# A change to a kernel

A Trainium2 kernel in raw Bass. Each change is traced through the code before it is run; then its result is given, and at the end why.

## The inputs

From the reference program:

~~~python
D_MODEL = 1024
BATCH = 1
SEQ = 512
DEPTH = 2
N_META = 16
N_MIXERS = 3
CHUNK = 64
LEAD_PAD = (-N_META) % CHUNK
RMS_EPS = 1e-6
D_FF = 4 * D_MODEL
GDN_QK_HEADS = 8
GDN_V_HEADS = 16
GDN_HEAD_DIM = 128
GDN_CONV = 4
GDN_QK_DIM = GDN_QK_HEADS * GDN_HEAD_DIM
GDN_V_DIM = GDN_V_HEADS * GDN_HEAD_DIM
GDN_CONV_DIM = 2 * GDN_QK_DIM + GDN_V_DIM
GDN_IN = GDN_CONV_DIM + GDN_V_DIM + 2 * GDN_V_HEADS
MLSTM_HEADS = 8
MLSTM_QK_DIM = D_MODEL // 2
MLSTM_V_DIM = D_MODEL
MLSTM_DQK = MLSTM_QK_DIM // MLSTM_HEADS
MLSTM_DV = MLSTM_V_DIM // MLSTM_HEADS
MLSTM_IN = 2 * MLSTM_QK_DIM + 2 * MLSTM_V_DIM + 2 * MLSTM_HEADS
GATE_SOFTCAP = 15.0
MLA_HEADS = 16
MLA_NOPE = 64
MLA_ROPE = 32
MLA_QK = MLA_NOPE + MLA_ROPE
MLA_V = 64
MLA_Q_RANK = 384
MLA_KV_RANK = 256
MLA_IN = MLA_Q_RANK + MLA_KV_RANK + MLA_ROPE
ROPE_THETA = 10000.0
Q_BLOCK = 128
N_GDN_LAYERS = len(range(0, DEPTH, N_MIXERS))
N_MLSTM_LAYERS = len(range(1, DEPTH, N_MIXERS))
DEPTH_2 = 1
CTX_LEN = 256
def setup_inputs(seed=0):
    out = dict(first_inputs(seed))
    for name, value in second_inputs(seed + 1).items():
        if name != "x":
            out[name + "_2"] = value
    return out
def setup_inputs(seed=0):
    import zlib
    import numpy as np
    out = dict(_drawn_inputs(seed))
    spreads = {}
    factors = {'gdn_norm': 3.801,
     'mlstm_norm': 8.0,
     'ctx_2': 5.472,
     'c_ctx_2': 8.0,
     'b_mod_2': 3.922,
     'norm1_g_2': 8.0,
     'norm2_g_2': 22.69,
     'ret_log_rate_2': 32.576,
     'ret_gn_g_2': 25.42,
     'q_norm_g_2': 8.0,
     'k_norm_g_2': 8.0,
     'final_norm_g_2': 7.536}
    for name, (base, spread) in spreads.items():
        noise = np.random.default_rng([zlib.crc32(name.encode()), seed]).standard_normal(out[name].shape)
        drawn = base * np.exp(spread * noise) if base else spread * noise
        out[name] = jnp.asarray(drawn.astype(out[name].dtype))
    for name, factor in factors.items():
        out[name] = (out[name] * factor).astype(out[name].dtype)
    return out
~~~

## The kernel

This version passes the check below. Parts that the changes do not touch are left out, as marked.

~~~python
from contextlib import ExitStack
import numpy as np
import concourse.bass as bass
from concourse import mybir
F32 = mybir.dt.float32
F32R = mybir.dt.float32r
U32 = mybir.dt.uint32
ALU = mybir.AluOpType
ACT = mybir.ActivationFunctionType
P = 128
D = 1024
KT = D // P
N_META, SEQ, CTX = 16, 512, 256
T = N_META + SEQ
EPS = 1e-6
# ... lines 16 to 20 left out
BLK = 16
# ... lines 22 to 24 left out
X_ROWS = 8 * N_BLK
# ... lines 26 to 28 left out
MH, MDK = 8, 64
GATE_CAP = 15.0
RH = 4
AH, AKV, AHD = 8, 2, 64
KEYS = SEQ + CTX
HB_COLS = 256
# ... lines 35 to 38 left out
HB_GDN_OUT = HB_GDN_IN + N_GDN_IN
N_Z = 8
HB_MLP0 = HB_GDN_OUT + 2 * N_Z
ONE_RAW, ONE_RAW_END = HB_GDN_OUT, HB_GDN_OUT + N_Z + 2
# ... lines 43 to 46 left out
HB_MLP1 = HB_MLS_OUT + 4
HB_B2_IN = HB_MLP1 + 32
N_B2_IN = 2816 // HB_COLS
HB_B2_OUT = HB_B2_IN + N_B2_IN
# ... lines 51 to 56 stand in the diff
for _name, _n in [("attn_norm0", 8), ("attn_norm1", 8), ("ffn_norm0", 8), ("ffn_norm1", 8), ("conv", 128),
                  ("gdn_norm", 1), ("mls_norm", 8), ("a_log", 1), ("dt_bias", 1), ("gate_bias", 1),
                  ("norm1_g", 8), ("norm2_g", 8), ("final_g", 8), ("ret_gn", 4), ("qk_norm", 6),
                  ("b_mod", 48), ("ret_rate", 8), ("l2_gain", 16)]:
    _param(_name, _n)
N_PARAMS = sum(w for _, w in PARAMS.values())
# ... lines 63 to 67 left out
SB_CONST = SB_H + KT * T * 4
CONST_BYTES = 5376
SB_XA = SB_CONST + CONST_BYTES
X_BYTES = KT * T * 4
SB_XB = SB_XA + 2 * X_BYTES
SB_G = SB_XB + 2 * X_BYTES
SB_END = 229368
class HalfBlock:
    def __init__(self, first, i=0, step=0):
        assert step % 2 == 0
        self.index = first + i * step if step else first
        self.turn = first // 2 + i * (step // 2) if step else first // 2
        self.slot = first % 2
        self.first, self.fixed = first, step == 0
        self.raw_slot = 1 if self.fixed and ONE_RAW <= first < ONE_RAW_END else self.slot
    def after(self, n):
        out = HalfBlock(self.first + n)
        if not self.fixed:
            out.index, out.turn = self.index + n, self.turn - self.first // 2 + (self.first + n) // 2
            out.fixed = False
        return out
    def exists(self):
        return not self.fixed or self.first < N_HB
def build_program(nc, A, out):
    with ExitStack() as ctx:
        sems = {}
        def S(name):
            if name not in sems:
                sems[name] = ctx.enter_context(nc.semaphore(name))
            return sems[name]
# ... lines 98 to 100 left out
        class Region:
            def __init__(self, start, end):
                self.next, self.end = start, end
            def take(self, name, shape, dt=F32):
                t = at(name, shape, self.next, dt)
                self.next += -(-int(np.prod(shape[1:])) * 4 // 32) * 32
                assert self.next <= self.end, (name, self.next - self.end)
                return t
# ... lines 109 to 113 left out
        ident = con.take("ident", [P, P])
# ... lines 115 to 119 left out
        head_stat = con.take("head_stat", [P, 96])
        head_one = con.take("head_one", [P, 16], F32R)
        head_st = [head_one[:, 8 * c:8 * c + 8] for c in range(2)]
        xa_hi = at("xa_hi", [P, KT, T], SB_XA, F32R)
        xa_lo = at("xa_lo", [P, KT, T], SB_XA + X_BYTES, F32R)
        xb_hi = at("xb_hi", [P, KT, T], SB_XB, F32R)
        xb_lo = at("xb_lo", [P, KT, T], SB_XB + X_BYTES, F32R)
        ps = ctx.enter_context(nc.psum_tensor("ps", [P, 8, 512], F32))
        def prm(name, i=None):
            a, n = PARAMS[name]
            return par[:, a:a + n] if i is None else par[:, a + i:a + i + 1]
        def prm_dyn(name, i):
            return par[:, bass.ds(i + PARAMS[name][0], 1)]
# ... lines 133 to 202 left out
        FULL = [(0, 0, T // 2), (1, T // 2, T // 2)]
        LATE = [(0, N_META, SEQ)]
        SH = (SEQ + 4) // 2
        SHIFTED = [(0, N_META - 4, SH), (1, N_META - 4 + SH, SH)]
        SHIFT_COLS = slice(N_META - 4, N_META)
        IN_ALL = (2 + 2 + 3 + 2 + 6) * 16
# ... lines 209 to 211 left out
        def pair(c, pieces):
            n = pieces[0][2]
            return ps[:, 2 * c:2 * c + len(pieces), 0:n]
# ... lines 215 to 220 left out
        def pe_hb(pe, hb, xhi, xlo, pieces, evac, tile, tiles=2, per_k=None, extra=None, at_=0, step=2, between=None, during=None, freed=None):
# ... lines 222 to 244 left out
        def act_split(act, hb):
            if not hb.exists():
                return
            act.wait_ge(S(f"w_raw{hb.slot}"), hb.turn * 16 + 16)
            if not (hb.fixed and hb.first < 2):
                act.wait_ge(S("tiles_done"), hb.index * 2 - 2)
            act.activation(whi[:, hb.slot], raw[:, hb.raw_slot], ACT.Copy).then_inc(S("w_hi"), 1)
        def dve_split(dve, hb):
            if not hb.exists():
                return
            dve.wait_ge(S("w_hi"), hb.index + 1)
            dve.tensor_tensor(wlo[:, hb.slot], raw[:, hb.raw_slot], whi[:, hb.slot].bitcast(F32),
                              ALU.subtract).then_inc(S("w_lo"), 1)
# ... lines 258 to 265 left out
        def pe_norm_sums(pe, turn, pieces, sq=n_sq, bank=7):
# ... lines 267 to 275 left out
        def pe_norm_rows(pe, turn, pieces, to=6):
# ... lines 277 to 282 left out
        def pe_norm(pe, turn, pieces, sq=n_sq, to=6):
            pe_norm_sums(pe, turn, pieces, sq, bank=4)
            pe_norm_rows(pe, turn, pieces, to)
        def pool_norm(pool, turn, pieces, sq=n_sq):
            for k in range(1, accumulated(turn) + 1):
                pool.wait_ge(S("norm_sq"), turn * KT + k + 1)
                if k > 1:
                    pool.wait_ge(S("norm_acc"), acc_before(turn) + k - 1)
                pool.tensor_tensor(flat(sq[:, 0], pieces), flat(sq[:, 0], pieces), flat(sq[:, k], pieces), ALU.add)\
                    .then_inc(S("norm_acc"), 1)
# ... lines 293 to 308 left out
        def act_norm(act, turn, use, y, pieces, dst=None, beside=None):
            hi = (dst or (xa_hi, xa_lo))[0]
# ... lines 311 to 329 left out
        def dve_norm(dve, turn, use, y_turn, src, pieces, gain, shift=None, dst=None, at_=6, split=None):
            hi, lo = dst or (xa_hi, xa_lo)
# ... lines 332 to 354 left out
        def pe_head_sums(pe, base, i, first, n, sq, buf, pieces, heads=1):
# ... lines 356 to 361 left out
        def pe_headnorm(pe, turn, base, n, sq, roots, pieces, heads=1, bufs=2, sums=True):
# ... lines 363 to 374 left out
            _, hi, lo = roots
# ... lines 376 to 385 left out
        def act_head_squares(act, base, n, src, first, sq, pieces, bufs=2):
            with act.Fori(0, n // bufs) as i:
                for c in range(bufs):
                    if bufs != n:
                        fixed_wait(act)
                        act.wait_ge(S("head_sums"), i * bufs + (base + c + 1 - bufs))
                    act.activation(flat(sq[:, c], pieces), flat(src[:, bass.ds(i * bufs + (first + c), 1)].rearrange("p a t -> p (a t)"), pieces),
                                   ACT.Square).then_inc(S("head_sq"), 1)
        def act_headnorm(act, turn, base, n, roots, pieces, heads=1):
            rows = n * heads
            act.wait_ge(S("head_rows"), turn + 1)
            for to in roots[:2]:
                act.activation(cols(to[0:rows], pieces), ps[0:rows, 6:6 + len(pieces), 0:pieces[0][2]], ACT.Sqrt).then_inc(S("head_rstd"), 1)
            with act.Fori(0, n // 2) as i:
                for c in range(2):
                    fixed_wait(act)
                    act.wait_ge(S("head_all"), i * 2 + (base + c + 1))
                    row = ident[0:rows, bass.ds(i * (2 * heads) + c * heads, heads)]
                    to = head_st[c][0:rows, 0:1]
                    if heads > 1:
                        to = hn_st[c][0:rows].rearrange("p (y t) -> p y t", y=heads)
                        row = row[:, :, None].to_broadcast([rows, heads, P // heads])
                    act.activation(to, row, ACT.Copy)\
                        .then_inc(S("head_st"), 1)
        def dve_headnorm(dve, turn, base, n, roots, src, first, pieces, mean, gain, heads=1, split=None):
            chunks, size = token_chunks(pieces)
            x = head_stat[0:size, 0:n * len(chunks) * heads]
            dve.wait_ge(S("head_sums"), base + n)
            dve.tensor_scalar(x, ps[0:size, 4, 0:n * len(chunks) * heads], mean, EPS, ALU.mult, ALU.add).then_inc(S("head_inv"), 1)
            dve.wait_ge(S("head_inv"), 2 * turn + 1)
            dve.reciprocal(x, x).then_inc(S("head_inv"), 1)
            if split:
                dve_split(dve, split)
            root_, hi, lo = (flat(x[0:n * heads], pieces) for x in roots)
            dve.wait_ge(S("head_rstd"), 2 * turn + 2)
            dve.tensor_tensor(lo, root_, hi.bitcast(F32), ALU.subtract).then_inc(S("head_lo"), 1)
            with dve.Fori(0, n // 2) as i:
                for c in range(2):
                    dve.wait_ge(S("head_all"), i * 2 + (base + c + 3))
                    x = cols(src[:, bass.ds(i * 2 + (first + c), 1)].rearrange("p a t -> p (a t)"), pieces)
                    dve.scalar_tensor_tensor(x, x, gain(i * 2 + c), ps[:, 4 + 2 * c:4 + 2 * c + len(pieces), 0:pieces[0][2]],
                                             ALU.mult, ALU.mult).then_inc(S("head_out"), 1)
# ... lines 428 to 444 left out
        def pe_two_layers(pe, base, first, groups, pieces, norm, peel=False, sums=None, squared=None, up=None):
            def group(i, hb, start=False):
                for j in range(4):
                    opening = dict(between=lambda: pe_norm_sums(pe, sums, pieces),
                                   during=((1, KT // 2), lambda: pe_norm_rows(pe, sums, pieces))) if start and j == 0 else {}
# ... lines 450 to 503 left out
        def dve_two_layers(dve, base, first, groups, pieces, scale=None, beside=None, rows=None, scaled=None, biased=False):
# ... lines 505 to 508 left out
            def group(i, hb, last=False):
# ... lines 510 to 538 left out
                for j in range(4):
                    dve_down(dve, "two_ev", hb.after(4 + j), j, pieces, scale, scaled=scaled if last else None,
                             split=not (last and j == 3 and scaled is None))
# ... lines 542 to 566 left out
        def pe_gdn_in(pe):
            pe.sem_inc(S("head_all"), 2)
# ... lines 569 to 575 left out
            pe_hb(pe, gdn_hb(0, 0), xa_hi, xa_lo, FULL, "conv_x", 0, between=lambda: pe_norm_sums(pe, 0, FULL),
                  during=((1, KT // 2), lambda: pe_norm_rows(pe, 0, FULL)))
# ... lines 578 to 621 left out
            dve.sem_inc(S("head_out"), 2)
            dve.wait_ge(S("head_sums"), 16)
            dve.tensor_scalar(x, ps[0:size, 4, 0:16 * len(chunks)], 1.0, EPS, ALU.mult, ALU.add).then_inc(S("head_inv"), 1)
            dve.wait_ge(S("head_inv"), 1)
            dve.reciprocal(x, x).then_inc(S("head_inv"), 1)
        def dve_l2_low(dve):
            root_, hi, lo = (x[0:16] for x in l2_roots)
            dve.wait_ge(S("head_rstd"), 2)
            dve.tensor_tensor(lo, root_, hi.bitcast(F32), ALU.subtract).then_inc(S("head_lo"), 1)
# ... lines 631 to 808 left out
        def pe_gdn(pe, join):
# ... lines 810 to 851 left out
            def half(t):
# ... lines 853 to 885 left out
                def freed(x):
# ... lines 887 to 972 left out
            for g, (hi, lo) in enumerate(((xa_hi, xa_lo), (xb_hi, xb_lo))):
                for j in range(4):
                    first = g == 0 and j == 0
                    pe_hb(pe, HalfBlock(HB_GDN_OUT + N_Z + 4 * g + j), hi, lo, FULL, "two_ev", 2 * KT + 8 * g + 2 * j,
                          per_k=("two_lo", KT * g + 2) if j == 0 else None, freed=evicted if first else None,
                          between=last_sums if first else None, during=((1, 5), last_roots_rows) if first else None)
            pe.sem_inc(S("head_all"), 16)
# ... lines 980 to 1080 left out
        def dve_gdn(dve):
# ... lines 1082 to 1104 left out
            def merge(s, b, wait, step):
                def part(at_):
# ... lines 1107 to 1110 left out
                between = g_P1[0:X_ROWS, b * s * s:(b + 1) * s * s].rearrange("p (i j) -> p i j", i=s)
                left, right, to = ((part(s), part((BLK + 1) * s), between), (part(0), between, part(s)))[step // 2]
# ... lines 1113 to 1359 left out
            act.sem_inc(S("head_sq"), 16)
            act.sem_inc(S("head_rows"), 1)
# ... lines 1362 to 1377 left out
        def dve_gdn_out(dve):
# ... lines 1379 to 1383 left out
            def low(t):
                hi, lo = (xa_hi, xa_lo) if t < KT else (xb_hi, xb_lo)
# ... lines 1386 to 1394 left out
            dve.sem_inc(S("head_out"), 16)
            dve.sem_inc(S("head_lo"), 1)
# ... lines 1397 to 1442 left out
            pe_hb(pe, HalfBlock(HB_MLS_GATES), xa_hi, xa_lo, FULL, "in_ev", 0, tiles=1, per_k=("norm_lo", 2 * KT), at_=4)
# ... lines 1444 to 1777 left out
            act.sem_inc(S("head_sq"), 8)
            act.sem_inc(S("head_st"), 8)
# ... lines 1780 to 1789 left out
        def dve_mls_out(dve):
            dve.sem_inc(S("out_ev"), 2)
            dve.sem_inc(S("head_out"), 8)
            dve.wait_ge(S("head_sums"), 40)
# ... lines 1794 to 1796 left out
            ins.then_inc(S("head_inv"), 1)
            dve.wait_ge(S("head_inv"), 5)
            dve.reciprocal(head_stat[0:CH, 0:8 * NCH], head_stat[0:CH, 0:8 * NCH]).then_inc(S("head_inv"), 1)
            root_, hi, lo = (x[0:8] for x in mh_roots)
            dve.wait_ge(S("head_rstd"), 6)
            dve.tensor_tensor(lo, root_, hi.bitcast(F32), ALU.subtract).then_inc(S("head_lo"), 1)
            dve.wait_ge(S("c_og"), NCH)
            def gated(t):
                dve.wait_ge(S("head_all"), 32 + 2 + t + 1)
                if t >= 2:
                    dve.wait_ge(S("gated_lo"), t - 1)
                dve.tensor_tensor(flat(mh_y[:, t % 2], LATE), ml[:, 8 + t, N_META:T], ps[:, 4 + t % 4, 0:SEQ], ALU.mult).then_inc(S("gated_y"), 1)
            def low(t):
                dve.wait_ge(S("gated_hi"), t + 1)
                dve.scalar_tensor_tensor(flat(xb_lo[:, t], LATE), flat(mh_y[:, t % 2], LATE), prm("mls_norm", t), flat(xb_hi[:, t], LATE).bitcast(F32),
                                         ALU.mult, ALU.subtract).then_inc(S("gated_lo"), 1)
# ... lines 1813 to 1817 left out
            for j in range(4):
                dve_down(dve, "out_ev", HalfBlock(HB_MLS_OUT + j), j, LATE, scaled=(3, lambda k: prm("ffn_norm1", k)))
        def pe_mls_out(pe):
            for j in range(4):
                pe_hb(pe, HalfBlock(HB_MLS_OUT + j), xb_hi, xb_lo, LATE, "out_ev", 2 * j, per_k=("gated_lo", 0) if j == 0 else None)
        TOK = [(0, 0, SEQ)]
        CTXP = [(0, 0, CTX)]
        b2_r = Region(SB_G, SB_END)
        b_rope = b2_r.take("b_rope", [P, 4, SEQ])
# ... lines 1827 to 1832 stand in the diff
        b_ctx_at = b2_r.next
        b_ctx = b2_r.take("b_ctx", [P, KT, CTX])
        b_mod = b2_r.take("b_mod", [P, MOD_GROUPS, 12])
        b_modc = b2_r.take("b_modc", [P, MOD_GROUPS, 4])
        mod_r = b2_r.take("mod_r", [P, 16])
        b_gain = b2_r.take("b_gain", [P, 3, KT])
        bc_r = Region(b_ctx_at, b_ctx_at + KT * CTX * 4)
# ... lines 1840 to 1844 left out
        b_half = bc_r.take("b_half", [P, 2])
# ... lines 1846 to 1850 left out
        ctx_sq = at("ctx_sq", [P, KT, CTX], SB_G + (KT + 6) * T * 4)
        bc_hi = at("bc_hi", [P, KT, CTX], SB_XB, F32R)
        bc_lo = at("bc_lo", [P, KT, CTX], SB_XB + KT * CTX * 4, F32R)
        bt_r = Region(SB_XB + 2 * KT * CTX * 4, SB_G)
        b_tau = bt_r.take("b_tau", [P, 2, SEQ + 3 * P])
        b_perm = bt_r.take("b_perm", [P, 2, P])
        r_qd = [[bt_r.take(f"r_qd{x}{d}", [P, SEQ]) for d in range(2)] for x in range(2)]
        b2_y = at("b2_y", [P, 2, 2 * SH], bt_r.next - 4 * SEQ * 4)
        r_w = [at(f"r_w{x}", [P, 4, SEQ], SB_XB + x * 4 * SEQ * 4) for x in range(2)]
        rt_r = Region(SB_XA, SB_XB)
# ... lines 1861 to 1870 stand in the diff
        a_kd = at("a_kd", [P, AKV, KEYS], SB_G + SEQ * 4)
        a_vt = bc_r.take("a_vt", [P, KEYS // P, P])
        aa_r = Region(SB_XA, rt_r.next)
        a_qst = [at("a_qst0", [P, SEQ], rt_r.next), aa_r.take("a_qst1", [P, SEQ])]
        rn_roots = head_roots("rn", aa_r.next)
        rn_sq = aa_r.take("rn_sq", [P, RH, T])
        a_vst = aa_r.take("a_vst", [P, KEYS // P, AHD])
# ... lines 1878 to 1886 left out
        def act_mod_c(act):
            act.wait_ge(S("in"), IN_FIRST + 32 + 48 + 32)
            act.activation(mod_c[:, :, :], mod_c[:, :, :], ACT.Silu).then_inc(S("mod_c"), 1)
# ... lines 1890 to 1903 left out
        def dve_mod_sums(dve, i, j):
# ... lines 1905 to 1907 left out
            for x in range(2):
                c, who = (j % 2, x) if j < 4 else (x, 0)
                n = 2 * j + x
                to = 12 + 2 * m + c if who else 2 * m + c
                dve.wait_ge(S("mod_sum"), i * MOD_SUMS + (n + 3))
                dve.scalar_tensor_tensor(mod_x[:, n % 2] if j < 4 else mod_w[:, m % 3, c], mod_w[:, m % 3, c], 1.0, mod_c[:, who], ALU.mult, ALU.mult,
                                         accum_out=mod_r[:, to:to + 1]).then_inc(S("mod_sum"), 1)
# ... lines 1915 to 1940 left out
        def dve_gains(dve, which, known):
            dve.wait_ge(S("mod_d"), known)
            for n in which:
                scale, g = ((mod_tiles("scale1"), "norm1_g"), (b_modc[:, 2:4, :], "norm1_g"), (mod_tiles("scale2"), "norm2_g"))[n]
                w = scale.shape[2]
                dve.scalar_tensor_tensor(b_gain[:, n, :].rearrange("p (a b) -> p a b", b=w), scale, 1.0,
                                         prm(g).rearrange("p (a b) -> p a b", b=w), ALU.add, ALU.mult).then_inc(S("mod_d"), 1)
            dve.wait_ge(S("mod_d"), known + len(which))
        def dve_mod(dve):
            dve_gains(dve, range(2, 3), GAINS1 + 1)
        def act_gains(act):
# ... lines 1952 to 1998 stand in the diff
                act.wait_ge(S("in_ev"), N_IN_BEFORE + 2 + t + 1)
# ... lines 2000 to 2014 stand in the diff
            dve_norm_rows(dve, 4, LATE)
# ... lines 2016 to 2028 stand in the diff
        def dve_decays(dve):
            dve.wait_ge(S("in"), IN_ALL)
            dve.wait_ge(S("gates_a"), MLS_A + 2)
            dve.tensor_scalar(b_big[:, :], b_e[:, :], 0.0625, None, ALU.is_ge).then_inc(S("gates_d"), 1)
            dve.tensor_scalar(b_s[:, :], b_e[:, :], 1.0 / N_SERIES, None, ALU.mult).then_inc(S("gates_d"), 1)
            for n in range(N_SERIES - 1, 0, -1):
                dve.wait_ge(S("gates_d"), MLS_D + N_SERIES - n + 1)
                dve.scalar_tensor_tensor(b_s[:, :], b_s[:, :], 1.0 / n, b_e[:, :], ALU.add, ALU.mult).then_inc(S("gates_d"), 1)
            dve.wait_ge(S("gates_d"), MLS_D + N_SERIES + 1)
            dve.tensor_tensor(b_lg[:, :], b_lg[:, :], b_s[:, :], ALU.add).then_inc(S("gates_d"), 1)
            dve.wait_ge(S("gates_d"), MLS_D + N_SERIES + 2)
            dve.tensor_tensor(b_lg[:, :], b_lg[:, :], b_big[:, :], ALU.mult).then_inc(S("gates_d"), 1)
            dve.wait_ge(S("gates_d"), MLS_D + N_SERIES + 3)
            dve.tensor_tensor(b_lg[:, :], b_lg[:, :], b_s[:, :], ALU.subtract).then_inc(S("gates_d"), 1)
            dve.wait_ge(S("gates_d"), MLS_D + N_SERIES + 4)
# ... lines 2044 to 2078 stand in the diff
                    q = b_q[:, bass.ds(i * 2 + x, 1), :].rearrange("p a t -> p (a t)")
                    pool.wait_ge(S("r_qe"), i * 4 + (2 * x + 2))
                    pool.sem_inc(S("pool_steps"), 1)
                    for d in range(2):
                        pool.tensor_tensor(r_qd[x][d][:, :], r_qd[x][d][:, :], q, ALU.mult).then_inc(S("q_decayed"), 1)
        def act_ret(act):
            act.sem_inc(S("r_out"), 2)
            with act.Fori(0, RH // 2) as i:
# ... lines 2087 to 2093 left out
                for x in range(2):
                    act.wait_ge(S("v_turned"), i * 2 + (MLS_HALVES + x + 1))
                    act.activation(r_vT[x][:, :, :], ps[:, 4 * x, :].rearrange("p (a t) -> p a t", a=4), ACT.Copy).then_inc(S("v_copied"), 1)
                for x in range(2):
                    act.wait_ge(S("r_sd"), i * 2 + (x + 1))
                    act.activation(r_S[x][:, :, :], ps[:, 4 * x, 0:2 * P].rearrange("p (a t) -> p a t", a=2), ACT.Copy).then_inc(S("r_S"), 1)
# ... lines 2100 to 2104 left out
        def dve_ret(dve):
            with dve.Fori(0, RH // 2) as i:
                for x in range(2):
                    fixed_wait(dve)
                    dve.wait_ge(S("r_o"), i * 2 + (x + 1))
                    dve.tensor_copy(r_st[x][:, :], b_kv[:, bass.ds(i * 2 + x, 1), :].rearrange("p a t -> p (a t)")).then_inc(S("r_st"), 1)
# ... lines 2111 to 2192 left out
        def dve_ret_stats(dve):
            x = head_stat[:, 0:RH * RET_CHUNKS]
            dve.wait_ge(S("head_sums"), RET_BASE + RH)
            dve.tensor_scalar(x, ps[:, 7, 0:RH * RET_CHUNKS], 1.0 / P, EPS, ALU.mult, ALU.add).then_inc(S("head_inv"), 1)
            dve.wait_ge(S("head_inv"), 2 * RET_TURN + 1)
            dve.reciprocal(x, x).then_inc(S("head_inv"), 1)
        def pe_ret_rows(pe):
            pe.wait_ge(S("head_inv"), 2 * RET_TURN + 2)
            for j in range(RET_CHUNKS):
                mm = pe.transpose(ps[0:RH, 7, j * P:(j + 1) * P], head_stat[:, j * RH:(j + 1) * RH], ident[:, :])
            mm.then_inc(S("head_rows"), 1)
        def act_ret_roots(act):
            act.activation(head_one[0:RH, 0:RH], ident[0:RH, 0:RH], ACT.Copy).then_inc(S("head_st"), 1)
            act.wait_ge(S("head_rows"), RET_TURN + 1)
            for to in rn_roots[:2]:
                act.activation(to[0:RH, 0:SEQ], ps[0:RH, 7, :], ACT.Sqrt).then_inc(S("head_rstd"), 1)
        def dve_ret_low(dve):
            root_, hi, lo = (x[0:RH, 0:SEQ] for x in rn_roots)
            dve.wait_ge(S("head_rstd"), 2 * RET_TURN + 2)
            dve.tensor_tensor(lo, root_, hi.bitcast(F32), ALU.subtract).then_inc(S("head_lo"), 1)
        def pe_ret_factor(pe, t):
            if t == 0:
                pe.wait_ge(S("head_lo"), RET_TURN + 1)
                pe.wait_ge(S("head_st"), RET_BASE + 1)
            else:
                pe.wait_ge(S("head_out"), RET_BASE + t + 2)
# ... lines 2219 to 2221 left out
            mm.then_inc(S("head_all"), 1)
        def dve_ret_scaled(dve, t):
            dve.wait_ge(S("head_all"), RET_BASE + t + 3)
            dve.scalar_tensor_tensor(b_q[:, t, :], b_q[:, t, :], prm("ret_gn", t), ps[:, 7, :], ALU.mult, ALU.mult)\
                .then_inc(S("head_out"), 1)
        def pe_att_values(pe):
            for t in range(KEYS // P):
                mm = pe.transpose(ps[:, 5 + 2 * (t // 4), (t % 4) * P:(t % 4 + 1) * P], b_av[:, t * P:(t + 1) * P], ident[:, :])
            mm.then_inc(S("at_vT"), 1)
        def act_att_values(act):
            act.wait_ge(S("at_vT"), 1)
            for n, m in ((0, 4), (1, 2)):
# ... lines 2234 to 2239 stand in the diff
                    dve.tensor_copy(a_kd[to, kv, 0:CTX], b_qk[at_, 5, 0:CTX])
                    dve.tensor_copy(a_kd[to, kv, CTX:KEYS], b_qk[at_, 4, :])
        N_IT = 2 * AKV
        N_UNIT = 8 * N_IT
# ... lines 2244 to 2248 left out
        def pool_att_queries(pool, it, y):
            if it:
                pool.wait_ge(S("at_s"), 8 * it - 4 + 4 * y)
            pool.tensor_tensor(a_qst[y][:, :], b_qk[:, it, :], b_half[:, y:y + 1].to_broadcast([P, SEQ]), ALU.mult).then_inc(S("at_q"), 1)
        def pool_att(pool):
            for it in range(N_IT):
# ... lines 2255 to 2258 left out
                pool.tensor_copy(a_vst[:, :, :], a_vt[:, :, it // 2 * AHD:it // 2 * AHD + AHD]).then_inc(S("at_q"), 1)
# ... lines 2260 to 2394 left out
        def dve_final(dve):
            dve_norm_stats(dve, 7, LATE, bank=4)
            dve.wait_ge(S("norm_all"), 8)
            for k in range(KT):
                x = cols(h[:, k], LATE)
                dve.scalar_tensor_tensor(x, x, prm("final_g", k), root(LATE), ALU.mult, ALU.mult).then_inc(S("norm_y"), 1)
        def sp_final(sp):
            for k in range(KT):
                sp.wait_ge(S("norm_y"), KT + k + 1)
                sp.dma_start(out[:, k, :], flat(h[:, k], LATE)).then_inc(S("out"), 16)
            sp.wait_ge(S("out"), 16 * KT)
        @block.sync
        def _(sp):
            def load(slot, index, parity=None):
                sp.dma_start(raw[:, slot].rearrange("p k c -> p (k c)"), A["weights"][bass.ds(index, 1), :, :].rearrange("a p n -> (a p) n"))\
                    .then_inc(S(f"w_raw{slot if parity is None else parity}"), 16)
# ... lines 2411 to 2418 left out
            sp.dma_start(ident[:, :], A["ident"]).then_inc(S("in"), 16)
            load(1, 1)
            with sp.Fori(1, (HB_GDN_OUT + 1) // 2) as i:
                for s in range(2):
                    sp.wait_ge(S("w_lo"), i * 2 + (s - 1))
                    load(s, i * 2 + s)
            sp_gdn(sp, load_at)
# ... lines 2426 to 2432 stand in the diff
            if N_HB % 2:
                sp.wait_ge(S("w_lo"), N_HB - 2)
                load(0, N_HB - 1)
            sp_final(sp)
        @block.gpsimd
        def _(pool):
            st = Stages(pool, "POOL")
            pool.memset(ones[:, :], 1.0).then_inc(S("set"), 1)
            pool.memset(conv_in[:, :, 0:3], 0.0).then_inc(S("set"), 1)
            for step in [
                lambda: (pool_gdn_gates(pool), pool_norm(pool, 0, FULL), pool.wait_ge(S("gates_z"), 2),
# ... lines 2444 to 2451 stand in the diff
            ]:
                step()
                st.end()
        @block.scalar
        def _(act):
# ... lines 2457 to 2461 left out
            act.sem_inc(S("in_ev"), 2)
            act.sem_inc(S("ctx_ev"), 2)
# ... lines 2464 to 2470 left out
            for step in [
                lambda: (act_split(act, HalfBlock(2)), act_norm_stats(act, 0, FULL), act_gdn_in(act)),
                lambda: (act_gdn(act), act_gdn_out(act),
# ... lines 2474 to 2478 left out
                         act_two_layers(act, 6, HB_MLP1, 4, LATE, ACT.Relu, 4, beside=act_mod_load, rows=3, scaled=lambda k: gain_col(0, k),
                                        opening=lambda: act_gains(act)),
                         act_norm_stats(act, 4, LATE),
                         act_squares(act, 5, b_ctx, CTXP, sq=ctx_sq),
# ... lines 2483 to 2493 stand in the diff
                         act_norm_stats(act, 7, LATE)),
            ]:
                step()
                st.end()
        @block.vector
        def _(dve):
# ... lines 2500 to 2506 left out
            for step in [
                lambda: dve_gdn_in(dve),
                lambda: (dve_gdn(dve), dve_gdn_out(dve),
# ... lines 2510 to 2513 left out
                         dve_mod_start(dve),
                         dve_two_layers(dve, 6, HB_MLP1, 4, LATE, beside=dve_mod_sums, rows=3, scaled=(4, lambda k: gain_col(0, k))),
                         dve_mod(dve),
                         dve_b2_rows(dve),
# ... lines 2518 to 2528 stand in the diff
                         dve_final(dve)),
            ]:
                step()
                st.end()
        @block.tensor
        def _(pe):
            st = Stages(pe, "PE")
            pe.wait_ge(S("set"), 2)
            pe.wait_ge(S("in"), IN_FIRST)
            for step in [
                lambda: pe_gdn_in(pe),
                lambda: (pe_gdn(pe, st.join),
                         pe_two_layers(pe, 2, HB_MLP0, 4, FULL, norm=1, sums=1),
                         pe_mls_in(pe),
                         pe_mls(pe),
                         pe_mls_rows(pe),
# ... lines 2545 to 2552 stand in the diff
                         pe.wait_ge(S("shift_lo"), 2),
                         pe_two_layers(pe, 10, HB_MLP2, 4, LATE, norm=6, peel=True, sums=6, squared=("out_ev", 2 * KT + 2), up=SHIFTED),
                         pe_norm(pe, 7, LATE)),
            ]:
# ... lines 2557 to 2620 left out
def host_constants():
# ... lines 2622 to 2633 left out
    pair = np.zeros((MH, 4, P), np.float32)
# ... lines 2635 to 2668 left out
~~~

## The check

Each version is built for the chip and then run in the instruction-level simulator with its race detector on. The run must end, and the outputs must be finite and agree with the reference within bounds. A version can fail by a data race, a semaphore race, a deadlock, NaN or inf, wrong values, a read of memory that it has not written, or a refusal by the build. The simulator fills memory that was never written with NaN and refuses most reads of bytes that still belong to an earlier tile.

## Change 1, to the kernel above

~~~diff
--- before.py
+++ after.py
@@ -51,6 +51,9 @@
 HB_MLP2 = HB_B2_OUT + 4
 N_HB = HB_MLP2 + 32
 MOD_GROUPS = 4
+B2_ORDER = [8, 9, 10, 0, 1, 2, 3, 4, 5, 6, 7]
+FIRST_PAIR = (HB_B2_OUT + 1) // 2
+B2_AQ, B2_AK, B2_AV, B2_RQ, B2_RK, B2_RV, B2_G = 0, 4, 5, 6, 10, 14, 18
 PARAMS = {}
 def _param(name, n):
     PARAMS[name] = (sum(w for _, w in PARAMS.values()), n)
@@ -1827,6 +1830,7 @@
         b2_r = Region(SB_G + 4 * 2 * T * 2, SB_END)
         b_q = b2_r.take("b_q", [P, RH, SEQ])
         b_kv = b2_r.take("b_kv", [P, RH, 2 * KEYS])
+        B_G_AT = b2_r.next
         b_g = b2_r.take("b_g", [P, RH, SEQ])
         b_qk = b2_r.take("b_qk", [P, 6, SEQ])
         b_av = b2_r.take("b_av", [P, KEYS])
@@ -1861,10 +1865,12 @@
         r_st, r_tt, r_vT, r_ck, r_cv, r_S = ([rt_r.take(f"r_{n}{x}", [P] + w) for x in range(2)]
                                              for n, w in (("st", [2 * KEYS]), ("tt", [SEQ + 3 * P]), ("vT", [4, P]), ("ck", [2, 2, P]),
                                                           ("cv", [2, P]), ("S", [2, P])))
-        rr_r = Region(SB_XA, SB_XB)
+        rr_r = Region(B_G_AT, B_G_AT + RH * SEQ * 4)
         rope_c = rr_r.take("rope_c", [P, 2, SEQ])
         rope_s = rr_r.take("rope_s", [P, 2, SEQ])
+        rr_r = Region(B_G_AT - (RH - 1) * 2 * KEYS * 4, B_G_AT)
         hn_roots = head_roots("hn", rr_r.next)
+        rr_r.next += 2 * T * 4
         hn_sq = rr_r.take("hn_sq", [P, 6, T])
         hn_st = [rr_r.take(f"hn_st{c}", [P, P], F32R) for c in range(2)]
         ret_y = at("ret_y", [P, SEQ], SB_G)
@@ -1952,47 +1958,111 @@
             act.wait_ge(S("mod_d"), GAINS1)
             act_shift_high(act, "shift1")
         N_IN_BEFORE = 2 * N_MLS_IN
-        N_CTX_TILES = 8
+        HEAD_TURN, HEAD_BASE, HEADS = 3, 40, 12
+        def pe_b2_heads(pe):
+            for t in range(6):
+                pe.wait_ge(S("head_sq"), HEAD_BASE + t + 1)
+                for j in range(SEQ // P):
+                    mm = pe.matmul(ps[:, 4, j * HEADS + 2 * t:j * HEADS + 2 * t + 2], hn_sq[:, t, j * P:(j + 1) * P], b_half[:, :],
+                                   start=True, stop=True)
+                mm.then_inc(S("head_sums"), 1)
+            pe.wait_ge(S("b2_out"), B2_AV + 1)
+            pe_att_values(pe)
+        def pe_b2_head_rows(pe):
+            pe.wait_ge(S("head_inv"), 2 * HEAD_TURN + 2)
+            for j in range(SEQ // P):
+                mm = pe.transpose(ps[0:HEADS, 6, j * P:(j + 1) * P], head_stat[:, j * HEADS:(j + 1) * HEADS], ident[:, :])
+            mm.then_inc(S("head_rows"), 1)
+        def pe_b2_factors(pe, i):
+            if i == 0:
+                pe.wait_ge(S("head_lo"), HEAD_TURN + 1)
+                pe.wait_ge(S("at_keys"), 2)
+            for c in range(2):
+                pe.wait_ge(S("head_st"), HEAD_BASE + 2 * i + c + 1)
+                pe.wait_ge(S("head_out"), HEAD_BASE + 2 * i + c + 1)
+                for part in hn_roots[1:]:
+                    mm = pe.matmul(ps[:, 4 + c, :], hn_st[c][0:HEADS, :], part[0:HEADS, 0:SEQ], start=part is hn_roots[1], stop=part is hn_roots[2])
+                mm.then_inc(S("head_all"), 1)
+        def act_b2_squares(act, tiles):
+            for t in tiles:
+                act.wait_ge(S("b2_out"), min(t, B2_AK) + 1)
+                if t > B2_AK:
+                    act.wait_ge(S("ctx_ev"), 2 + 1)
+                act.activation(hn_sq[:, t, 0:SEQ], b_qk[:, t, :], ACT.Square).then_inc(S("head_sq"), 1)
+        def act_b2_roots(act):
+            act.wait_ge(S("head_rows"), HEAD_TURN + 1)
+            for to in hn_roots[:2]:
+                act.activation(to[0:HEADS, 0:SEQ], ps[0:HEADS, 6, :], ACT.Sqrt).then_inc(S("head_rstd"), 1)
+        def act_b2_head_rows(act, i):
+            for c in range(2):
+                act.wait_ge(S("head_all"), HEAD_BASE + 2 * i + c + 1)
+                t = 2 * i + c
+                act.activation(hn_st[c][0:HEADS].rearrange("p (y t) -> p y t", y=2),
+                               ident[0:HEADS, 2 * t:2 * t + 2][:, :, None].to_broadcast([HEADS, 2, P // 2]), ACT.Copy).then_inc(S("head_st"), 1)
+        def dve_b2_head_stats(dve):
+            x = head_stat[:, 0:HEADS * SEQ // P]
+            dve.wait_ge(S("head_sums"), HEAD_BASE + 6)
+            dve.tensor_scalar(x, ps[:, 4, 0:HEADS * SEQ // P], 1.0 / AHD, EPS, ALU.mult, ALU.add).then_inc(S("head_inv"), 1)
+            dve.wait_ge(S("head_inv"), 2 * HEAD_TURN + 1)
+            dve.reciprocal(x, x).then_inc(S("head_inv"), 1)
+        def dve_b2_head_low(dve):
+            root_, hi, lo = (x[0:HEADS, 0:SEQ] for x in hn_roots)
+            dve.wait_ge(S("head_rstd"), 2 * HEAD_TURN + 2)
+            dve.tensor_tensor(lo, root_, hi.bitcast(F32), ALU.subtract).then_inc(S("head_lo"), 1)
+        def dve_b2_scaled(dve, i):
+            for c in range(2):
+                t = 2 * i + c
+                dve.wait_ge(S("head_all"), HEAD_BASE + t + 3)
+                dve.scalar_tensor_tensor(b_qk[:, t, :], b_qk[:, t, :], prm("qk_norm", t), ps[:, 4 + c, :], ALU.mult, ALU.mult)\
+                    .then_inc(S("head_out"), 1)
         def pe_b2_in(pe):
             ctx_of = (bc_hi, bc_lo, CTX)
-            def copied(n):
-                return lambda c: pe.wait_ge(S("ctx_ev"), n + (c + 1))
+            def block_of(j, ctx_before=None, between=None, during=None):
+                copied = None if ctx_before is None else lambda c: pe.wait_ge(S("ctx_ev"), ctx_before + c + 1)
+                pe_hb(pe, HalfBlock(HB_B2_IN + j), xa_hi, xa_lo, SHIFTED, "in_ev", N_IN_BEFORE + 2 * j,
+                      extra=ctx_of if copied else None, freed=copied, between=between, during=during)
             pe.wait_ge(S("shift_lo"), 1)
             pe_hb(pe, HalfBlock(HB_B2_IN), xa_hi, xa_lo, SHIFTED, "in_ev", N_IN_BEFORE, per_k=("norm_lo", 4 * KT),
                   freed=lambda c: pe.wait_ge(S("two_ev"), 16 * 10 + 1 + c),
                   between=lambda: pe_norm_sums(pe, 4, LATE), during=((1, KT // 2), lambda: pe_norm_rows(pe, 4, LATE)))
             pe_norm(pe, 5, CTXP, sq=ctx_sq, to=5)
-            pe_hb(pe, HalfBlock(HB_B2_IN + 1), xa_hi, xa_lo, SHIFTED, "in_ev", N_IN_BEFORE + 2)
+            block_of(1)
             pe.wait_ge(S("norm_lo"), 6 * KT)
-            with pe.Fori(0, 2) as i:
-                for s in range(2):
-                    pe_hb(pe, HalfBlock(HB_B2_IN + 2, i, 2).after(s), xa_hi, xa_lo, SHIFTED, "in_ev", i * 4 + (N_IN_BEFORE + 4 + 2 * s), extra=ctx_of,
-                          freed=copied(i * 4 + 2 * s))
-            with pe.Fori(0, 2) as i:
-                for s in range(2):
-                    pe_hb(pe, HalfBlock(HB_B2_IN + 6, i, 2).after(s), xa_hi, xa_lo, SHIFTED, "in_ev", i * 4 + (N_IN_BEFORE + 12 + 2 * s))
-            pe_hb(pe, HalfBlock(HB_B2_IN + 10), xa_hi, xa_lo, SHIFTED, "in_ev", N_IN_BEFORE + 20, extra=ctx_of, freed=copied(N_CTX_TILES))
+            block_of(2, ctx_before=0)
+            pe.wait_ge(S("in"), IN_ALL)
+            block_of(3, between=lambda: pe_b2_heads(pe), during=((1, KT // 2), lambda: pe_b2_head_rows(pe)))
+            block_of(4, between=lambda: pe_b2_factors(pe, 0))
+            pe_b2_factors(pe, 1)
+            block_of(5, ctx_before=2, between=lambda: pe_b2_factors(pe, 2))
+            for j in range(6, 9):
+                block_of(j, ctx_before=2 * j - 8)
+            for j in range(9, N_B2_IN):
+                block_of(j)
         def act_b2_loads(act):
             for n, (to, name) in enumerate(((b_rope, "rope"), (b_tau, "tau"), (b_perm, "perm"), (b_pos, "pos"),
                                             (b_lpos, "lpos"), (b_half, "half"))):
                 act.dma_start(to[:, :, :] if len(to.shape) == 3 else to[:, :], A[name]).then_inc(S("in"), 16)
         def act_b2_in(act, first, last):
             for t in range(first, last):
-                n, func, ctx_to = t % 4, ACT.Identity, None
-                if t < 4:
-                    to = b_q[:, n, :]
-                elif t < 8:
-                    to, ctx_to = b_kv[:, n, 0:SEQ], b_kv[:, n, 2 * SEQ:2 * SEQ + CTX]
-                elif t < 12:
-                    to, ctx_to = b_kv[:, n, SEQ:2 * SEQ], b_kv[:, n, 2 * SEQ + CTX:2 * KEYS]
-                elif t < 16:
-                    to, func = b_g[:, n, :], ACT.Silu
-                elif t < 20:
-                    to = b_qk[:, n, :]
-                elif t == 20:
+                func, ctx_to = ACT.Identity, None
+                if t < B2_AK:
+                    to = b_qk[:, t, :]
+                elif t == B2_AK:
                     to, ctx_to = b_qk[:, 4, :], b_qk[:, 5, 0:CTX]
+                elif t == B2_AV:
+                    to, ctx_to = b_av[:, CTX:KEYS], b_av[:, 0:CTX]
+                elif t < B2_RK:
+                    to = b_q[:, t - B2_RQ, :]
+                elif t < B2_RV:
+                    to, ctx_to = b_kv[:, t - B2_RK, 0:SEQ], b_kv[:, t - B2_RK, 2 * SEQ:2 * SEQ + CTX]
+                elif t < B2_G:
+                    to, ctx_to = b_kv[:, t - B2_RV, SEQ:2 * SEQ], b_kv[:, t - B2_RV, 2 * SEQ + CTX:2 * KEYS]
                 else:
-                    to, ctx_to = b_av[:, CTX:KEYS], b_av[:, 0:CTX]
+                    to, func = b_g[:, t - B2_G, :], ACT.Silu
+                if t == B2_RK + 1:
+                    act.wait_ge(S("head_out"), HEAD_BASE + 2 + 6)
+                if t == B2_G:
+                    act.wait_ge(S("rope_o"), len(ROPES))
                 if ctx_to is not None:
                     act.wait_ge(S("tiles_done"), (HB_B2_IN * 2 + t + 1))
                     act.activation(ctx_to, ps[:, 6 + t % 2, 0:CTX], ACT.Copy).then_inc(S("ctx_ev"), 1)
@@ -2000,15 +2070,44 @@
                 act.activation(to, b2_y[:, t % 2, 4:4 + SEQ], func, bias=b2_y[:, t % 2, 3:4]).then_inc(S("b2_out"), 1)
                 if t % 2 and t < 2 * N_B2_IN - 1:
                     act_split(act, HalfBlock(HB_B2_IN + t // 2 + 2))
+                if t == 3:
+                    act_b2_squares(act, range(0, 4))
+                if t == 5:
+                    act.wait_ge(S("set"), 8 + 8 + 1)
+                    act_b2_squares(act, range(4, 6))
+                if t == 6:
+                    act_att_values(act)
+                    act_b2_roots(act)
+                    act_b2_head_rows(act, 0)
+                if t in (8, 9):
+                    act_b2_head_rows(act, t - 7)
+                if t == 13:
+                    act_decay_rates(act)
         def dve_b2_in(dve, first, last):
             for t in range(first, last):
                 dve.wait_ge(S("tiles_done"), HB_B2_IN * 2 + t + 1)
                 if t >= 2:
                     dve.wait_ge(S("b2_out"), t - 1)
-                dve.scalar_tensor_tensor(b2_y[:, t % 2, :].rearrange("p (a b) -> p a b", b=SH), pair(t % 2, SHIFTED), P ** -0.5 if t < 4 else 1.0,
+                dve.scalar_tensor_tensor(b2_y[:, t % 2, :].rearrange("p (a b) -> p a b", b=SH), pair(t % 2, SHIFTED),
+                                         P ** -0.5 if B2_RQ <= t < B2_RK else 1.0,
                                          cols(rstd, SHIFTED), ALU.mult, ALU.mult).then_inc(S("in_ev"), 1)
                 if t % 2 and t < 2 * N_B2_IN - 1:
                     dve_split(dve, HalfBlock(HB_B2_IN + t // 2 + 2))
+                if t == 6:
+                    dve_b2_head_stats(dve)
+                if t == 7:
+                    dve_b2_head_low(dve)
+                if 8 <= t <= 10:
+                    dve_b2_scaled(dve, t - 8)
+                if 9 <= t <= 13:
+                    dve_rope(dve, t - 9)
+                if 14 <= t <= 17:
+                    dve_rope(dve, 2 * t - 23)
+                    dve_rope(dve, 2 * t - 22)
+                if t == 18:
+                    dve_att_keys(dve)
+                if t == 19:
+                    dve_decays(dve)
         def dve_b2_rows(dve):
             dve.memset(rstd[:, SHIFT_COLS], 1.0).then_inc(S("shift_one"), 1)
             dve_norm_stats(dve, 4, LATE)
@@ -2016,13 +2115,14 @@
             dve.wait_ge(S("shift_one"), 1)
             dve.wait_ge(S("norm_r"), RAW_TURNS.index(4) + 1)
         def pool_b2_in(pool):
-            pool.memset(b_qk[:, 5, CTX:SEQ], 0.0)
+            pool.memset(b_qk[:, 5, CTX:SEQ], 0.0).then_inc(S("set"), 1)
         MLS_A, MLS_D = GDN_A + 9, GDN_D + 27
-        def act_decays(act):
+        def act_decay_rates(act):
             act.wait_ge(S("in"), IN_ALL)
             act.activation(b_e[:, :], prm("ret_rate"), ACT.Exp).then_inc(S("gates_a"), 1)
             act.wait_ge(S("gates_a"), MLS_A + 1)
             act.activation(b_lg[:, :], b_e[:, :], ACT.Ln, bias=1.0, scale=-1.0).then_inc(S("gates_a"), 1)
+        def act_decays(act):
             act.wait_ge(S("gates_d"), MLS_D + N_SERIES + 6)
             act.activation(b_dec[:, :, :, :], b_dec[:, :, :, :], ACT.Exp).then_inc(S("gates_a"), 1)
         N_SERIES = 8
@@ -2044,35 +2144,34 @@
             for d in range(2):
                 dve.tensor_tensor(b_dec[:, d], b_lg[:, d * RH:(d + 1) * RH, None].to_broadcast([P, RH, 2]),
                                   b_lpos[:, d, None, :].to_broadcast([P, RH, 2]), ALU.mult).then_inc(S("gates_d"), 1)
-        ROPES = [(b_q[:, t, :], 0) for t in range(RH)] + [(b_kv[:, t, 0:SEQ], 0) for t in range(RH)] + \
-                [(b_qk[:, t, :], 1) for t in range(5)]
-        NORMED = 2 * RH
-        def pe_rope(pe, tiles):
-            for t in tiles:
-                x, kind = ROPES[t]
-                if t >= 4:
-                    pe.wait_ge(S("rope_s"), t - 3)
-                if t == NORMED:
-                    pe.wait_ge(S("head_out"), 46 + 2)
-                pe.matmul(ps[:, t % 4, :], b_perm[:, kind, :], x, start=True, stop=True).then_inc(S("rope_x"), 1)
+        ROPES = [(b_qk[:, t, :], 1) for t in range(5)] + [(b_q[:, t, :], 0) for t in range(RH)] + \
+                [(b_kv[:, t, 0:SEQ], 0) for t in range(RH)]
+        TURNED = ([(a, a ^ 64, 64) for a in range(0, P, 64)], [(a, a ^ 32, 32) for a in range(0, P, 32)])
+        def turned_before(n):
+            return sum(len(TURNED[kind]) for _, kind in ROPES[:n])
+        def rope_ready(eng, n):
+            if n < 5:
+                eng.wait_ge(S("head_out"), HEAD_BASE + 2 + n + 1)
+            else:
+                eng.wait_ge(S("b2_out"), B2_RQ + (n - 5) + 1)
         def pool_rope(pool):
             pool.wait_ge(S("in"), IN_ALL)
-            for t, (x, kind) in enumerate(ROPES):
-                if t >= 2:
-                    pool.wait_ge(S("rope_o"), t - 1)
-                if t == NORMED:
-                    pool.wait_ge(S("head_out"), 46 + 2)
-                pool.tensor_tensor(rope_c[:, t % 2], x, b_rope[:, 2 * kind], ALU.mult).then_inc(S("rope_c"), 1)
-        def dve_rope(dve, tiles):
-            for t in tiles:
-                x, kind = ROPES[t]
-                dve.wait_ge(S("rope_x"), t + 1)
-                if t >= 2:
-                    dve.wait_ge(S("rope_o"), t - 1)
-                dve.tensor_tensor(rope_s[:, t % 2], ps[:, t % 4, :], b_rope[:, 2 * kind + 1], ALU.mult).then_inc(S("rope_s"), 1)
-                dve.wait_ge(S("rope_s"), t + 1)
-                dve.wait_ge(S("rope_c"), t + 1)
-                dve.tensor_tensor(x, rope_c[:, t % 2], rope_s[:, t % 2], ALU.add).then_inc(S("rope_o"), 1)
+            for n, (x, kind) in enumerate(ROPES):
+                rope_ready(pool, n)
+                if n >= 2:
+                    pool.wait_ge(S("rope_o"), n - 1)
+                pool.tensor_tensor(rope_c[:, n % 2], x, b_rope[:, 2 * kind], ALU.mult).then_inc(S("rope_c"), 1)
+        def dve_rope(dve, n):
+            x, kind = ROPES[n]
+            dve.wait_ge(S("in"), IN_ALL)
+            rope_ready(dve, n)
+            if n >= 2:
+                dve.wait_ge(S("rope_o"), n - 1)
+            for a, b, w in TURNED[kind]:
+                dve.tensor_tensor(rope_s[b:b + w, n % 2], x[a:a + w], b_rope[a:a + w, 2 * kind + 1], ALU.mult).then_inc(S("rope_s"), 1)
+            dve.wait_ge(S("rope_s"), turned_before(n + 1))
+            dve.wait_ge(S("rope_c"), n + 1)
+            dve.tensor_tensor(x, rope_c[:, n % 2], rope_s[:, n % 2], ALU.subtract).then_inc(S("rope_o"), 1)
         def pool_ret(pool):
             with pool.Fori(0, RH // 2) as i:
                 for x in range(2):
@@ -2234,6 +2333,7 @@
                 act.activation(a_vt[:, 4 * n:4 * n + m, :], ps[:, 5 + 2 * n, 0:m * P].rearrange("p (a t) -> p a t", a=m), ACT.Copy)\
                     .then_inc(S("at_keys"), 1)
         def dve_att_keys(dve):
+            dve.wait_ge(S("rope_o"), len(ROPES))
             for kv in range(AKV):
                 for y in range(2):
                     to, at_ = slice(64 * y, 64 * y + 64), slice(64 * kv, 64 * kv + 64)
@@ -2426,7 +2526,14 @@
             for n in range(ONE_RAW_END + 2, ONE_RAW_END + 3):
                 sp.wait_ge(S("w_lo"), n - 1)
                 load_at(n)
-            with sp.Fori((ONE_RAW_END + 3) // 2, N_HB // 2) as i:
+            with sp.Fori((ONE_RAW_END + 3) // 2, HB_B2_IN // 2) as i:
+                for s in range(2):
+                    sp.wait_ge(S("w_lo"), i * 2 + (s - 1))
+                    load(s, i * 2 + s)
+            for n in range(HB_B2_IN // 2 * 2, FIRST_PAIR * 2):
+                sp.wait_ge(S("w_lo"), n - 1)
+                load(n % 2, HB_B2_IN + B2_ORDER[n - HB_B2_IN] if HB_B2_IN <= n < HB_B2_OUT else n)
+            with sp.Fori(FIRST_PAIR, N_HB // 2) as i:
                 for s in range(2):
                     sp.wait_ge(S("w_lo"), i * 2 + (s - 1))
                     load(s, i * 2 + s)
@@ -2444,8 +2551,7 @@
                          pool.memset(g_diag[:, :, :], 0.0).then_inc(S("set"), 1), pool.memset(qkv[:, :, T:TP], 0.0).then_inc(S("set"), 1),
                          pool.memset(g_S[:, :, :], 0.0).then_inc(S("set"), 1), pool_differences(pool, 0)),
                 lambda: (pool_gdn(pool), pool_norm(pool, 1, FULL), pool_norm(pool, 2, FULL), pool_mls_gates(pool), pool_mls(pool),
-                         pool_norm(pool, 3, LATE), pool_norm(pool, 4, LATE), pool_norm(pool, 5, CTXP, sq=ctx_sq), pool_b2_in(pool)),
-                lambda: pool_rope(pool),
+                         pool_norm(pool, 3, LATE), pool_norm(pool, 4, LATE), pool_norm(pool, 5, CTXP, sq=ctx_sq), pool_b2_in(pool), pool_rope(pool)),
                 lambda: (pool_ret(pool), pool_att_queries(pool, 0, 0)),
                 lambda: pool_att(pool),
                 lambda: (pool_norm(pool, 6, LATE), pool_norm(pool, 7, LATE)),
@@ -2483,11 +2589,9 @@
                          act_b2_in(act, 0, 2),
                          act_norm(act, 5, 5, 0, CTXP, dst=(bc_hi, bc_lo)),
                          act_b2_loads(act),
-                         act_b2_in(act, 2, 2 * N_B2_IN)),
-                lambda: (act_head_squares(act, 40, 6, b_qk, 0, hn_sq, TOK, bufs=6),
-                         act_split(act, HalfBlock(HB_B2_OUT + 1)), act_decays(act),
-                         act_headnorm(act, 3, 40, 6, hn_roots, TOK, heads=2), act_att_values(act)),
-                lambda: act_ret(act),
+                         act_b2_in(act, 2, 2 * N_B2_IN),
+                         act_decays(act)),
+                lambda: (act_split(act, HalfBlock(HB_B2_OUT + 1)), act_ret(act)),
                 lambda: act_att(act),
                 lambda: (act_b2_out(act),
                          act_two_layers(act, 10, HB_MLP2, 4, LATE, ACT.Relu, 7, rows=6, biased=True),
@@ -2518,11 +2622,7 @@
                          dve_b2_in(dve, 0, 2),
                          dve_norm(dve, 5, 5, 0, b_ctx, CTXP, lambda k: gain_col(1, k), shift=(ctx_shift, 0), dst=(bc_hi, bc_lo), at_=5),
                          dve_b2_in(dve, 2, 2 * N_B2_IN)),
-                lambda: (dve_rope(dve, range(0, 4)), dve_decays(dve),
-                         dve_headnorm(dve, 3, 40, 6, hn_roots, b_qk, 0, TOK, 1.0 / AHD, lambda i: prm_dyn("qk_norm", i), heads=2,
-                                      split=HalfBlock(HB_B2_OUT + 1)),
-                         dve_rope(dve, range(4, len(ROPES)))),
-                lambda: (dve_ret(dve), dve_att_keys(dve)),
+                lambda: (dve_ret(dve), dve_split(dve, HalfBlock(HB_B2_OUT + 1))),
                 lambda: dve_att(dve),
                 lambda: (dve_b2_out(dve),
                          dve_two_layers(dve, 10, HB_MLP2, 4, LATE, scale=lambda k: mod_col("gate2", k), rows=6, biased=True),
@@ -2545,8 +2645,6 @@
                          pe_mls_out(pe),
                          pe_two_layers(pe, 6, HB_MLP1, 4, LATE, norm=3, sums=3, squared=("out_ev", KT + 2)),
                          pe_b2_in(pe)),
-                lambda: (pe.wait_ge(S("in"), IN_ALL), pe_rope(pe, range(0, 4)), pe_att_values(pe),
-                         pe_headnorm(pe, 3, 40, 6, hn_sq, hn_roots, TOK, heads=2, bufs=6), pe_rope(pe, range(4, len(ROPES)))),
                 lambda: pe_ret(pe),
                 lambda: pe_att(pe),
                 lambda: (pe_b2_out(pe),
~~~

### Trace

**Step 1, the hunks in order.**
- Constants: `B2_ORDER`, `FIRST_PAIR`, tile offsets `B2_AQ`..`B2_G`.
- `B_G_AT` records where `b_g` starts.
- `rope_c`, `rope_s` move into `b_g`; `hn_roots`, `hn_sq`, `hn_st` move into `b_kv[1..3]`.
- New head-norm pieces are woven into the input blocks: PSUM banks 4 to 7, `head_*`, `at_vT`, `at_keys`.
- `pe_b2_in` is unrolled; context tiles are now in blocks 2 and 5 to 8.
- `act_b2_in`, `dve_b2_in` are re-indexed, with hooks by `t`.
- `pool_b2_in` gains a `set` increment; `act_decays` is split.
- Rope goes from a PE permutation to partition-shifted DVE writes, with a subtract.
- `dve_att_keys` waits for `rope_o`.
- SP loads are reordered; one stage disappears on Pool, ACT, DVE and PE.

**Step 2, weights.** The old tile order was q 0-3, k 4-7, v 8-11, g 12-15, aq 16-19, ak 20, av 21. `B2_ORDER` loads halves 8, 9, 10 first, giving aq 0-3, ak 4, av 5, then q 6-9, k 10-13, v 14-17, g 18-21. This equals the constants. In SP, `sp.wait_ge(S("w_lo"), n - 1)` with `load(n % 2, ...)` is the Fori rule at index n. Either parity of `HB_B2_IN` leaves no gap: the first loop ends at `HB_B2_IN // 2`, the unrolled range starts at twice that, and the last loop starts at `FIRST_PAIR`.

**Step 3, space.** From SB_G, `b_q` starts at 8448, `b_kv` at 16640, `b_g` at 41216, `b_qk` at 49408, `b_av` at 61696 and `b_ctx` at 64768. The rope buffers take 4096 + 4096 = 8192, exactly `b_g`. The hn region starts at 41216 - 18432 = 22784, which is `b_kv[1]`. It uses 4224 + 12672 + 1024 = 17920 of 18432. The layout inside `head_roots` is left out. If a third root runs into `hn_sq[0]`, its write follows `head_rstd`, and that follows all of `head_sums`, so the squares are dead.

**Step 4, earlier owners.** Does `hn_sq` (27008..39680) hit `ctx_sq` (29568..37760)? It does overlap. The first square is issued at ACT t=3, after `in_ev` of block 1; PE does `pe_norm(pe, 5, ...)` before block 1, and the Trainium skill's TensorE page says matmuls complete in program order. So `ctx_sq` has been read. `b_qk` is now written at t=0, and that waits for `in_ev`, which needs `rstd` of norm 4. Earlier owners of that area are in omitted lines.

**Step 5, later owners.** `b_kv[1]` is first written at t=11, after `act.wait_ge(S("head_out"), HEAD_BASE + 2 + 6)` = 48, placed before the context copy as well. `head_out` starts at 42, so 48 means all six tiles are scaled and every factor matmul is done. t=10 writes only `b_kv[0]`. `b_g` at t=18 waits `rope_o` 13.

**Step 6, head sums (block 3).** `head_sq` 41..46 come from ACT at t=3 and t=5. Tile 5 reads `b_qk[:, 5]`: its left half is covered by `ctx_ev` 3 (2 initial plus t=4), its right half by `set` >= 17. Is 17 the right total? The pool block prints five `set` increments and `pool_b2_in` one; the rest lie in omitted functions, so this count stays open. `b_half` is covered by `pe.wait_ge(S("in"), IN_ALL)`. Bank 4 was read by norm 5 before DVE reached t=2. Values go to banks 5 and 7 after `b2_out` 6; ACT's t=5 context copy out of bank 7 precedes that increment on a strict FIFO engine.

**Step 7, rows and roots.** DVE t=6 waits `head_sums` 46, and `head_inv` goes 6 to 8. PE transposes to bank 6 in tile 7, whose copy at t=4 is long done. ACT t=6 runs values, roots (`head_rstd` 8), then `head_st` 41, 42, with `head_all` already at 42. DVE t=7 sets `head_lo` 4. PE needs `head_inv` before tile 7 finishes, and DVE gives it at t=6 without tile 7, so no cycle forms.

**Step 8, factors.** i=0 (block 4) waits `head_lo` 4 and `at_keys` 2, freeing banks 4, 5. i=1 needs `head_st` 43, 44 (ACT t=8, after `head_all` 43, 44) and `head_out` 43, 44 (DVE t=8, after `head_all` 43, 44). i=2 inside block 5 needs 45, 46 from t=9 on both engines; these need only i=1, issued before block 5. DVE t=10 waits `head_all` 47, 48. Each bank is rewritten only after its `head_out`, and each `hn_st[c]` only after its `head_all`. The chain advances without a loop. Split weights for blocks 4 to 6 are produced before the hooks of t=5, 7 and 9.

**Step 9, context.** `ctx_before` 0, 2, 4, 6, 8 gives waits 1-2, 3-4, 5-6, 7-8, 9-10. Copies run t=4, 5 to 4, t=10, 11 to 6, up to t=16, 17 to 12. Each block waits for the previous pair's copies. Block 5 rewrites banks 6, 7; the roots in 6 and the values in 7 were read before `head_lo` 4 and `at_keys` 2.

**Step 10, rope order.** DVE does n=0..4 at t=9..13, then 5-6, 7-8, 9-10, 11-12 at t=14..17, thirteen in all. n=5 waits `b2_out` 7 (t=6), n=12 waits 14 (t=13). Pool reuses a slot after `rope_o` n-1. `turned_before` counts four pieces for kind 1, two for kind 0. The add in place waits both `rope_s` and `rope_c`, so x has been read.

**Step 11, rope operands and sign.** Both inputs start at `a` and only the output moves to `b`; the VectorE page's rule on two inputs in different quadrants is met. The factor is now `b_rope[a]` instead of `b_rope[b]`. With a plain swap in `b_perm` and a signed sine, `b_rope[a]` is `-b_rope[b]`, so `ALU.subtract` restores the old sum. With a signed permutation and plain sine it would be wrong in half the rows. `host_constants` is left out; the change of sign together with the change of row fits the first form.

**Step 12, keys and decays.** `a_kd` (SB_G+2048..8192) overlies `b_rope`; `dve.wait_ge(S("rope_o"), len(ROPES))` closes that for DVE and Pool readers. `b_qk[:, 5]` scaled at head_out 48: DVE later waits `b2_out` 12 at t=13, which ACT gave after seeing 48. The rates at ACT t=13 feed `gates_a`; DVE decays at t=19, and ACT's Exp follows its loop. `act_split` for `HB_B2_OUT + 1` precedes `act_ret`, and its DVE half follows `dve_ret`; `HB_B2_OUT` itself is split at t=19. Four engines lose one stage each, so joins agree.

**Step 13, weighing.** No printed line gives a cycle, an unordered access or an overrun. The riskiest new access is the scratch inside `b_kv[1..3]`, closed by the `head_out` 48 wait before t=11. Two things rest on unseen lines: the `set` total (a hang or a race if off) and the sine sign (wrong values if off). The forecast is a pass.

Verdict before the run: it passes the check (chance of passing: 78 in 100).

### Result

The version passed the check. It also gave the right result on a Trainium2 chip.

## Why change 1 passed

A near version failed with a data race:

~~~text
RaceCondition: Single-core race (core 0)
READ(b_qk_155) without proper synchronization with prior op WRITE(b_qk_155) which is Activation instruction #885, but this READ is only synchronized with Activation instructions through #878.
Prior Instruction I-2845 : ACT Activation wait:S[in_ev]>=29 out=[dt.float32@b_qk_155_set+1024:[[3072, 128], [1, 512]]] in=[dt.float32@b2_y_182_set+4:[[1032, 128], [1, 512]], dt.float32@b2_y_182_set+3:[[1032, 128], [1, 1]], 1, 0] func=ActivationFunctionType.Identity  update:S[b2_out]++1
[cut]
~~~

From that version to this one:

~~~diff
--- before.py
+++ after.py
@@ -1986,4 +1986,7 @@
         def act_b2_squares(act, tiles):
             for t in tiles:
+                act.wait_ge(S("b2_out"), min(t, B2_AK) + 1)
+                if t > B2_AK:
+                    act.wait_ge(S("ctx_ev"), 2 + 1)
                 act.activation(hn_sq[:, t, 0:SEQ], b_qk[:, t, :], ACT.Square).then_inc(S("head_sq"), 1)
         def act_b2_roots(act):
~~~

The easiest break is ACT squaring tiles it has just written itself. At `t == 3`, `act_b2_squares(act, range(0, 4))` reads `b_qk` tiles 0 to 3; their writes end in `.then_inc(S("b2_out"), 1)`. In this version `act.wait_ge(S("b2_out"), min(t, B2_AK) + 1)` makes tile 2 wait for 3 and tile 3 for 4. Tile 5 also waits for `ctx_ev` 3, the context copy at t=4.

The near version lacks just these waits. Its message names the write of `b_qk` at element 1024, which is tile 2 (512 elements each). The reader is cut; it is likely the Square of tile 2. Tiles 0 and 1 were already covered: DVE at t=3 waits `b2_out` 2 before its `in_ev` increment, and ACT waits on that. Tile 2 is the first one nothing orders.

The rule follows from the message and the added waits: the check does not take program order on ACT as ordering a read after a write; a completion wait does. The Trainium skill's VectorE page measures stale same-engine reads on DVE and for a ScalarE accumulator result used as `scale`; plain ScalarE tile reads are not measured there. Formerly the squares stood in the step after the input loop, and the `st.end()` between the two likely ordered them; `Stages` is left out. The near version on a chip: not run.

The trace in hindsight. Step 10 says "add in place" where the code has `ALU.subtract`; the order it argues holds. The outcome was right, but the decisive wait was missed: step 6 takes `head_sq` 41 to 46 from ACT without asking what orders each Square after ACT's own write of the tile. It cites `ctx_ev` 3 for tile 5 and omits the `b2_out` wait for tiles 0 to 4. Step 13 ranks the `b_kv` scratch as riskiest; its wait for `head_out` 48 does hold.

The pass settles two doubts for this program: the `set` total behind the wait for 17 (step 6), and the sine's sign in the left-out `host_constants` (step 11). Step 3's `head_roots` layout, step 4's earlier owners and step 12's stage joins also rested on left-out lines; no fault showed there.

To carry over. When work from a later stage is moved into the loop that produces its input, check that a wait or an explicit drain orders each read of a tile after that tile's write, even when the same engine does both.
